# A change to a kernel

A Trainium2 kernel in Tile. Each change is traced through the code before it is run; then its result is given, and at the end why.

## The inputs

From the reference program:

~~~python
D_MODEL = 1024
BATCH = 1
SEQ = 1024
DEPTH = 2
DN_HEADS = 8
DN_DK = 64
DN_DV = 64
DN_CONV = 5
DN_CHUNK = 64
ATTN_HEADS = 8
ATTN_KV_HEADS = 2
ATTN_GROUP = ATTN_HEADS // ATTN_KV_HEADS
ATTN_HD = 64
WINDOW = 128
ATTN_BLOCK = 128
ATTN_SPAN = ATTN_BLOCK + 2 * WINDOW
D_FF = 4 * D_MODEL
NORM_EPS = 1e-6
DN_QK = DN_HEADS * DN_DK
DN_V = DN_HEADS * DN_DV
DN_CONV_CH = 2 * DN_QK + DN_V
ATTN_Q = ATTN_HEADS * ATTN_HD
ATTN_KV = ATTN_KV_HEADS * ATTN_HD
IN_SPLITS = (DN_QK, DN_QK, DN_V, DN_V, 4 * DN_HEADS, ATTN_Q, ATTN_KV, ATTN_KV, 2 * D_MODEL)
IN_COLS = 2 * DN_QK + 2 * DN_V + 4 * DN_HEADS + ATTN_Q + 2 * ATTN_KV + 2 * D_MODEL
kernel_name = "hybrid_gdn_swa_bidir_encoder"
_first_inputs = setup_inputs
_narrow_inputs = setup_inputs
~~~

The reference program's inputs, by name, type and shape:

~~~text
x: float32 [1, 1024, 1024]
w_in: float32 [2, 1024, 4896]
conv_w: float32 [2, 5, 1536]
a_log: float32 [2, 2, 8]
dt_bias: float32 [2, 2, 8]
dn_norm_w: float32 [2, 64]
attn_sink: float32 [2, 8]
w_up_a: float32 [2, 512, 1024]
w_up_b: float32 [2, 512, 1024]
w_out: float32 [2, 1024, 1024]
norm_mix_pre: float32 [2, 1024]
norm_mix_post: float32 [2, 1024]
norm_mlp_pre: float32 [2, 1024]
norm_mlp_post: float32 [2, 1024]
w_mlp_in: float32 [2, 1024, 4096]
w_mlp_out: float32 [2, 4096, 1024]
~~~

## The kernel

This version passes the check below. Parts that the changes do not touch are left out, as marked.

~~~python
import numpy as np
from contextlib import ExitStack
import concourse.bass as bass
import concourse.tile as tile
from concourse import mybir
from concourse._compat import with_exitstack
F32 = mybir.dt.float32
F32R = mybir.dt.float32r
BF16 = mybir.dt.bfloat16
AF = mybir.ActivationFunctionType
ALU = mybir.AluOpType
AX = mybir.AxisListType.X
PSUM = bass.MemoryType.PSUM
P = 128
S = 1024
D = 1024
NT = S // P
DEPTH = 2
NH = 8
NPAIR = 4
DFF = 4096
EPS = 1e-6
NEG = -1.0e4
MASKED = -1.0e30
PAIR_STEP = 2
PAIR_AT = (-2, 0, 2, 2, 4, 5)
# ... lines 27 to 33 stand in the diff
C_DQ, C_DK, C_DV, C_DZ, C_GT, C_AQ, C_AK, C_AV, C_GA, C_GB = (
    0, 512, 1024, 1536, 2048, 2080, 2592, 2720, 2848, 3872)
def shape_constants():
    m = np.arange(P)[:, None]
    j = np.arange(P)[None, :]
    same = (m // 64) == (j // 64)
    m0, m1 = m < 64, m >= 64
    j0, j1 = j < 64, j >= 64
    one = lambda c: c.astype(np.float32)
    mats = [
        one(same & (m <= j)),
        one(same & (m >= j)),
        one(m <= j),
# ... lines 47 to 54 left out
    tri = np.stack(mats, axis=1)
# ... lines 56 to 59 left out
    ident = np.eye(P, dtype=np.float32)
    return ident, tri.astype(np.float32), bias.astype(np.float32)
@with_exitstack
def trunk(ctx, tc, x, w_in, conv_w, a_log, dt_bias, dn_norm_w, attn_sink, w_up_a, w_up_b, w_out,
# ... lines 64 to 66 left out
    V, A, G, T, SY = nc.vector, nc.scalar, nc.gpsimd, nc.tensor, nc.sync
    pool = lambda name, bufs=1, **k: tc.tile_pool(name=name, bufs=bufs, reuse_waits="tile", **k)
    def tap(name, ap):
        if taps is not None and name in taps:
            SY.dma_start(taps[name], ap)
    cst = ctx.enter_context(tc.tile_pool(name="cst", bufs=1))
# ... lines 73 to 81 left out
    def ps_mm(name, tag=None):
        if tag is None:
            tag = mm_tags[mm_n[0] % len(mm_tags)]
            mm_n[0] += 1
        return psm.tile([P, 512], F32, tag=tag, bufs=1 if tag == "d" else 2, name=name)
    def ps_ax(name, tag=None):
        if tag is None:
            tag = ("a", "b", "a", "b", "c")[ax_n[0] % 5]
            ax_n[0] += 1
        return psx.tile([P, 512], F32, tag=tag, bufs=1 if tag == "c" else 2, name=name)
    ident = cst.tile([P, P], F32, name="ident")
    SY.dma_start(ident, c_ident)
    mhalf = cst.tile([P, 16], F32, name="mhalf")
    V.memset(mhalf, -0.5)
    cw = cst.tile([P, 12, 2 * 5], F32, name="cw")
    nsink = cst.tile([P, 2, NH], F32, name="nsink")
    dnw = cst.tile([P, 2, 64], F32, name="dnw")
    dtb = cst.tile([P, 2, 16], F32, name="dtb")
    rate = cst.tile([P, 2, 16], F32, name="rate")
    def params():
        SY.dma_start(nsink, attn_sink.partition_broadcast(P))
        SY.dma_start(dnw, dn_norm_w.partition_broadcast(P))
        SY.dma_start(dtb, dt_bias.rearrange("l d h -> l (d h)").partition_broadcast(P))
        SY.dma_start(rate, a_log.rearrange("l d h -> l (d h)").partition_broadcast(P))
# ... lines 106 to 111 stand in the diff
            V.tensor_tensor(dst_lo, src, dst_hi, ALU.subtract)
        else:
            A.activation(dst_hi, src, AF.Copy, scale=scale)
            V.scalar_tensor_tensor(dst_lo, src, scale, dst_hi, ALU.mult, ALU.subtract)
    def weight_unit(wp, src, kk, n, name, tag="whl", scale=None):
        st = wp.tile([P, 1024], F32, tag="st", bufs=3, name="st_" + name)
        SY.dma_start(st[:, :kk * n].rearrange("p (k n) -> p k n", n=n), src)
        w = wp.tile([P, 2, 1024], F32R, tag=tag, bufs=5, name="w_" + name)
        split(w[:, 0, :kk * n], w[:, 1, :kk * n], st[:, :kk * n], scale)
# ... lines 121 to 135 stand in the diff
        ss = pl.tile([P, 1], F32, tag="nss", bufs=2, name="nss")
        A.activation(xn, xt, AF.Square, accum_out=ss)
        r = rstd_of(pl, ss, 1, 1.0 / D, "n")
        V.scalar_tensor_tensor(xn, xt, r[:, 0:1], wrow, ALU.mult, ALU.mult)
        dst = halves[t // 4]
        c0 = (t % 4) * P
        for q in range(2):
            ps = ps_ax("ps_nT")
            for k in range(4):
                T.transpose(ps[:, k * P:(k + 1) * P], xn[:, (4 * q + k) * P:(4 * q + k + 1) * P], ident)
            pv = ps.rearrange("p (k n) -> p k n", n=P)
            split(dst[:, 0, 4 * q:4 * q + 4, c0:c0 + P], dst[:, 1, 4 * q:4 * q + 4, c0:c0 + P], pv)
    def wrow_tile(pl, src, name):
        w = pl.tile([P, D], F32, tag="wrow", bufs=2, name=name)
        SY.dma_start(w, src.partition_broadcast(P))
# ... lines 151 to 153 left out
    for l in range(depth):
        last_layer = l == depth - 1
        dr = lambda shape, name, dt=F32: tc.dram_tile(shape, dt, name=f"{name}_{l}")
        Zd = dr([S, 512], "Zd")
        TMd = [dr([NPAIR, NT, P, P], f"TM{j}") for j in range(2)]
        GR = [dr([2, NT, NH, P], f"GR{k}") for k in range(2)]
        LKd = [dr([NT, P, NPAIR, 512], f"LK{d}") for d in range(2)]
        XDd = [[dr([64, 32, 32], f"XD{p}{d}") for d in range(2)] for p in range(NPAIR)]
        YDd = [[dr([64, 32, 32], f"YD{p}{d}") for d in range(2)] for p in range(NPAIR)]
        Yd = [dr([NPAIR, NT, P, P], f"Y{d}") for d in range(2)]
        Vvd = dr([NPAIR, NT, P, P], "Vv")
        OBd = [[dr([4, P, 2 * P], f"OB{kv}{hf}") for hf in range(2)] for kv in range(2)]
        TGd = [[dr([P, S], f"TG{g}{c}") for c in range(8)] for g in range(2)]
        MBd = [dr([P, S], f"MB{c}") for c in range(8)]
# ... lines 168 to 170 left out
        with pool(f"W12_{l}") as wp:
            wp_bufs = dict(tag="whl")
            dec = wp.tile([P, 2, NPAIR, NT], F32, name="dec")
            def traced_unit(loads, width, name):
                st = wp.tile([P, 1024], F32, tag="st", bufs=2, name="st_" + name)
                for o, n, src in loads:
                    SY.dma_start(st[:, :width].rearrange("p (k n) -> p k n", n=n[0])[:, :, o:o + n[1]], src)
                w = wp.tile([P, 2, 1024], F32R, tag="whl", bufs=3, name="w_" + name)
# ... lines 179 to 219 left out
            with pool(f"P1_{l}") as p1, ExitStack() as outer, ExitStack() as inner:
# ... lines 221 to 227 left out
                KDt = p1.tile([P, 2, NPAIR, NT, 2], F32, name="KDt")
# ... lines 229 to 272 left out
                for t, ps in formB("zB"):
                    z_out(ps, 176, 336, t)
                    A.copy(gsb[:, t, :], ps[:, 176:208])
                    pv = ps[:, 208:336].rearrange("p (a d) -> p a d", d=64)
                    split(Vs[:, t, :, 0, :], Vs[:, t, :, 1, :], pv)
                def key_unit():
                    hi, lo = win_unit("ak")
                    for hf in range(2):
                        ps = formA(hi, lo, hf, "ps_ak")
                        cs = slice(512 * hf, 512 * hf + 512)
# ... lines 283 to 302 left out
                if l == 0:
# ... lines 304 to 309 left out
                    V.tensor_scalar(cw, pc[:, :120].rearrange("p (c k) -> p c k", k=10), 0.5, None, ALU.mult)
# ... lines 311 to 314 left out
                dsd = pa.tile([P, 1024], F32, tag="c4", bufs=C4_BUFS, name="dsd")
                tri = [tri_a[:, m] for m in range(8)] + [dsc[:, 0:P], dsc[:, P:2 * P]]
                y, ab, sp = (dsc[:, 256 * i:256 * (i + 1)].rearrange("p (t c) -> p t c", c=32) for i in (1, 2, 3))
                Gt = dsd[:, 0:128].rearrange("p (d t h) -> p d t h", d=2, t=NT)
                LBt = dsd[:, 128:256].rearrange("p (d t h) -> p d t h", d=2, t=NT)
                GLt = dsd[:, 256:512]
                GRt = dsd[:, 512:768]
                V.tensor_tensor(y[:, :, 0:16], gsb[:, :, 0:16],
                                dtb[:, l].unsqueeze(1).to_broadcast([P, NT, 16]), ALU.add)
                V.tensor_scalar(y[:, :, 16:32], gsb[:, :, 16:32], -1.0, None, ALU.mult)
                V.scalar_tensor_tensor(ab, y, -1.0, y, ALU.mult, ALU.max)
                A.activation(ab, ab, AF.Exp, scale=-1.0)
                A.activation(ab, ab, AF.Ln, bias=1.0)
                V.scalar_tensor_tensor(sp, y, 0.0, ab, ALU.max, ALU.add)
                for d in range(2):
                    V.tensor_tensor(Gt[:, d], sp[:, :, 8 * d:8 * d + 8],
                                    rate[:, l, 8 * d:8 * d + 8].unsqueeze(1).to_broadcast([P, NT, 8]), ALU.mult)
                    V.tensor_scalar(LBt[:, d], sp[:, :, 16 + 8 * d:24 + 8 * d], -1.0, None, ALU.mult)
                V.tensor_scalar(Gt, Gt, -1.0, None, ALU.mult)
                pg = ps_ax("ps_g")
                for kind in range(2):
                    for d in range(2):
                        T.matmul(pg[:, (2 * kind + d) * 64:(2 * kind + d + 1) * 64], lhsT=tri[2 * kind + d],
                                 rhs=Gt[:, d].rearrange("p t h -> p (t h)"), start=True, stop=True)
                A.copy(GLt, pg[:, :256])
                pr = ps_ax("ps_gr")
                for kind in range(2):
                    T.transpose(pr[:, kind * P:(kind + 1) * P], GLt[:, kind * P:(kind + 1) * P], ident)
                A.copy(GRt, pr[:, :256])
                for kind in range(2):
                    SY.dma_start(GR[kind].rearrange("d t h i -> (d t h) i"), GRt[:, kind * P:(kind + 1) * P])
                pcs = ps_ax("ps_c")
                for d in range(2):
                    gv = Gt[:, d].rearrange("p t h -> p (t h)")
                    lb = LBt[:, d].rearrange("p t (r h) -> p t r h", h=2)
                    for m in range(3):
                        sl = slice((3 * d + m) * 64, (3 * d + m + 1) * 64)
                        lhs = tri[4 + 2 * d + m] if m < 2 else tri[8 + d]
                        T.matmul(pcs[:, sl], lhsT=lhs, rhs=gv, start=True, stop=True)
                        src = pcs[:, sl].rearrange("p (t r h) -> p t r h", t=NT, h=2)
# ... lines 355 to 360 stand in the diff
                        ps = formA(hi, lo, hf, "ps_gt")
                        tg_ = p1.tile([P, 512], F32, tag="ev", bufs=2, name="tg")
                        A.activation(tg_, ps, AF.Tanh, scale=0.5)
                        SY.dma_start(TGd[g][c][:, 512 * hf:512 * hf + 512], tg_)
                        yield
                def conv_tile(c, name):
                    hi, lo = win_unit(name)
                    pad = pa.tile([P, S + 4], F32, tag="pad", bufs=2, name="pad")
                    G.memset(pad[:, 0:2], 0.0)
                    G.memset(pad[:, S + 2:S + 4], 0.0)
                    for hf in range(2):
                        ps = formA(hi, lo, hf, "ps_cv")
                        A.copy(pad[:, 2 + 512 * hf:2 + 512 * (hf + 1)], ps)
                    cv = pa.tile([P, S], F32, tag="c4", bufs=C4_BUFS, name="cv")
                    wv = cw[:, c, 5 * l:5 * l + 5]
                    A.activation(cv, pad[:, 0:S], AF.Copy, scale=wv[:, 0:1])
                    for j in range(1, 5):
                        V.scalar_tensor_tensor(cv, pad[:, j:j + S], wv[:, j:j + 1], cv, ALU.mult, ALU.add)
                    th = pa.tile([P, S], F32, tag="c4", bufs=C4_BUFS, name="th")
                    A.activation(th, cv, AF.Tanh)
                    V.scalar_tensor_tensor(th, th, 1.0, cv, ALU.add, ALU.mult)
# ... lines 382 to 386 left out
                def attn_scores(kv, qb):
                    s0, s1 = max(0, qb - 1), min(NT, qb + 2)
                    w = (s1 - s0) * P
                    b0 = (s0 - qb + 1) * P
                    qs_ = slice(qb * P, qb * P + P)
                    ks_ = slice(s0 * P, s1 * P)
# ... lines 393 to 396 left out
                    for g in range(4):
                        ps = ps_ax("ps_s", "a")
                        T.matmul(ps[:, :w], lhsT=Qk[:, g, qs_], rhs=Kk[kv][:, 0, ks_], start=True, stop=False)
                        T.matmul(ps[:, :w], lhsT=Qk[:, g, qs_], rhs=Kk[kv][:, 1, ks_], start=False, stop=True)
                        sc = pa.tile([P, 3 * P], F32, tag="sc", bufs=SC_BUFS, name="sc")
                        V.tensor_tensor_reduce(out=sc[:, :w], in0=ps[:, :w], in1=biasb[:, b0:b0 + w],
                                               op0=ALU.add, op1=ALU.max, scale=0.125 * 2.0 ** -(4 * kv + g + 1), scalar=-3.0e38,
# ... lines 404 to 418 left out
                def attn_out(kv, qb, scs):
# ... lines 420 to 422 left out
                    pv = ps_ax("ps_pv", "c")
# ... lines 424 to 444 left out
                def attention(kv):
                    prev = None
                    for qb in range(NT):
                        scs = None
                        for r_ in attn_scores(kv, qb):
                            scs = r_
                            yield
                        if prev is not None:
                            yield from attn_out(*prev)
                        prev = (kv, qb, scs)
                    yield from attn_out(*prev)
                def conv_unit(nm):
                    j, p = "qkv".index(nm[1]), int(nm[2])
                    th = conv_tile(4 * j + p, nm)
                    tm = pa.tile([P, NT, P], F32, tag="c4", bufs=C4_BUFS, name="tm")
                    for q in range(2):
                        ps = ps_mm("ps_tm", "d")
                        for k in range(4):
                            T.transpose(ps[:, k * P:(k + 1) * P], th[:, (4 * q + k) * P:(4 * q + k + 1) * P], ident)
                        tq = tm[:, 4 * q:4 * q + 4, :]
                        A.copy(tq, ps.rearrange("p (t c) -> p t c", c=P))
                        if j == 2:
                            continue
                        sq = pa.tile([P, 512], F32, tag="sq", bufs=1, name="sq")
                        A.activation(sq, ps, AF.Square)
                        ss = pa.tile([P, 8], F32, tag="l2s", bufs=2, name="l2s")
                        V.tensor_reduce(ss, sq.rearrange("p (g d) -> p g d", d=64), op=ALU.add, axis=AX)
                        r = rstd_of(pa, ss, 8, 1.0, "l2")
                        if j == 0:
                            V.tensor_scalar(r, r, 0.125, None, ALU.mult)
                        tq = tq.rearrange("p t (h d) -> p (t h) d", d=64)
                        V.tensor_tensor(tq, tq, r.unsqueeze(2).to_broadcast([P, 8, 64]), ALU.mult)
                    SY.dma_start((TMd[j][p] if j < 2 else Vvd[p]).rearrange("t p c -> p t c"), tm)
                def dense(units):
                    for nm, _ in units:
                        if nm[0] == "a":
                            yield from query_unit(int(nm[2]))
                        else:
                            conv_unit(nm)
                            yield
                mm_tags[:] = ["m"]
                drain(dense(queries[:2]))
                weave(attention(0), dense(convs[:6]), each=(ATT_EACH, 1))
                drain(dense(queries[2:]))
                weave(attention(1), dense(convs[6:]), each=(ATT_EACH, 1))
# ... lines 490 to 496 stand in the diff
                def pair_load(p):
                    for j in (1, 0):
                        tms[p, j] = p1b.tile([P, NT, P], F32, tag="tm", bufs=TM_BUFS, name="tm")
                        SY.dma_start(tms[p, j], TMd[j][p].rearrange("t p c -> p t c"))
                pair_load(0)
                la_slots = [ct[:, 0:1024], ct[:, 1024:2048]]
                la_n = [0]
                Xt = ct[:, 2048:3072].rearrange("p (j i) -> p j i", i=32)
                Lraw = p1b.tile([P, 32, 32], F32, name="Lraw")
                Lxs = [ct[:, 3072:4096].rearrange("p (j i) -> p j i", i=32), p1b.tile([P, 32, 32], F32, name="Lx1")]
                Xis = [ct[:, 4096:5120].rearrange("p (i c) -> p i c", c=32), p1b.tile([P, 32, 32], F32, name="Xi1")]
                tmpx = ct[:, 5120:5376]
                Yts = [ct[:, 5376:6400].rearrange("p (a i) -> p a i", i=64),
# ... lines 510 to 514 left out
                def pair_prep(p):
                    KQ = KQs[p]
                    for q in range(2):
                        for j, tm in enumerate((tms[p, 1], tms[p, 0])):
                            ps = ps_ax("ps_kq")
                            for k in range(4):
                                T.transpose(ps[:, k * P:(k + 1) * P], tm[:, 4 * q + k, :], ident)
                            A.copy(KQ[:, 4 * q:4 * q + 4, j, :], ps.rearrange("p (t c) -> p t c", c=P))
                    for tg in range(4):
                        ts_ = slice(2 * tg, 2 * tg + 2)
                        es = []
                        for d in range(2):
                            g2 = p1b.tile([P, 4, P], F32, tag="gcb", bufs=4, name="g2")
                            SY.dma_start(g2, GR[0][d, ts_, 2 * p:2 * p + 2, :].partition_broadcast(P))
                            for ih in range(2):
                                gv = g2[:, :, 64 * ih:64 * ih + 64]
                                cv_ = Ct[:, d, ih, p, ts_].rearrange("p t h -> p (t h)")
                                G.tensor_tensor(gv, gv, cv_.unsqueeze(2).to_broadcast([P, 4, 64]), ALU.add)
                            sg = 1 if d == 0 else -1
                            G.affine_select(out=g2, in_=g2, pattern=[[0, 4], [sg, P]], compare_op=ALU.is_ge,
                                            fill=NEG, base=0, channel_multiplier=-sg)
                            A.activation(g2, g2, AF.Exp)
                            es.append(g2)
                        las = []
                        for d in range(2):
                            las.append(la_slots[la_n[0] % 2].rearrange("p (t h a i) -> p t h a i", t=2, h=2, a=2))
                            la_n[0] += 1
                        for h in range(2):
                            hs = slice(64 * h, 64 * h + 64)
# ... lines 544 to 555 left out
                def pair_gather(p):
                    Lx, Xi = Lxs[p % 2], Xis[p % 2]
                    for d in range(2):
                        for b in range(4):
                            src = LKd[d][:, 32 * b:32 * b + 32, p, :].rearrange(
# ... lines 561 to 597 left out
                def pair_merge(p):
                    for d in range(2):
                        Yt, Xs, O32, Psb = Yts[d], Xss[d], O32s[d], Psbs[d]
                        pp_ = ps_ax("ps_P")
                        py_ = ps_ax("ps_Y")
                        ppv = pp_.rearrange("p (a i) -> p a i", i=32)
                        pyv = py_.rearrange("p (a i) -> p a i", i=32)
                        for c in range(2):
                            bx, by = 2 * c + d, 2 * c + 1 - d
                            rx, ry = slice(32 * bx, 32 * bx + 32), slice(32 * by, 32 * by + 32)
                            for a in range(16):
                                T.matmul(ppv[ry, a, :], lhsT=O32[rx, a, :], rhs=Xs[rx, a, :], start=True, stop=True)
                            A.activation(Psb[ry], ppv[ry], AF.Copy, scale=-1.0)
                        for c in range(2):
                            bx, by = 2 * c + d, 2 * c + 1 - d
                            rx, ry = slice(32 * bx, 32 * bx + 32), slice(32 * by, 32 * by + 32)
                            cy = 32 * (by % 2)
                            for a in range(16):
                                T.matmul(pyv[rx, a, :], lhsT=Psb[ry, a, :], rhs=Yt[ry, a, cy:cy + 32],
                                         start=True, stop=True)
                            V.tensor_copy(Yt[rx, :, cy:cy + 32], pyv[rx])
                        for h in range(2):
                            SY.dma_start(Yd[d][p, :, :, 64 * h:64 * h + 64].rearrange("t p i -> p t i"),
                                         Yt[:, 8 * h:8 * h + 8, :])
                todo = []
                for p in range(NPAIR):
                    for fn, at in zip((pair_load, pair_prep, pair_gather, pair_inverse, pair_fetch, pair_merge), PAIR_AT):
                        if (fn, p) != (pair_load, 0):
                            todo.append((PAIR_STEP * p + at, p, fn))
                todo.sort(key=lambda e: e[:2])
                for i, (nm, _) in enumerate(gates[:-2]):
                    while todo and todo[0][0] <= i:
                        _, p, fn = todo.pop(0)
                        fn(p)
                    drain(gate_unit(int(nm[1]), int(nm[2])))
                for hf in range(2):
                    for nm, _ in gates[-2:]:
                        drain(gate_unit(int(nm[1]), int(nm[2]), (hf,)))
                for _, p, fn in todo:
                    fn(p)
                inner.close()
                p2 = inner.enter_context(pool(f"P2_{l}"))
# ... lines 640 to 796 stand in the diff
                mT = [act_tile(1, "mT0"), act_tile(2, "mT1")]
                for c2_ in range(4):
                    w_ = up_unit(f"ua{c2_}")
                    for cc in range(2):
                        c = 2 * c2_ + cc
                        for hf in range(2):
                            ps = up_mm(w_, cc, oaT, hf, "ps_ua")
                            ta = p3.tile([P, 512], F32, tag="ta", bufs=6, name="ta")
                            SY.dma_start(ta, TGd[0][c][:, 512 * hf:512 * hf + 512])
                            mb = p3.tile([P, 512], F32, tag="mb", bufs=6, name="mb")
                            SY.dma_start(mb, MBd[c][:, 512 * hf:512 * hf + 512])
                            V.scalar_tensor_tensor(ta, ta, 1.0, ps, ALU.add, ALU.mult)
                            G.tensor_tensor(ta, ta, mb, ALU.add)
                            split(mT[hf][:, 0, c, :], mT[hf][:, 1, c, :], ta, 0.5)
        with pool(f"W45_{l}") as wp:
            h2T = [None, None]
            with pool(f"P4_{l}") as p4:
# ... lines 814 to 816 left out
                for hf in range(2):
                    h2T[hf] = act_tile(hf, f"h2T{hf}")
                    mos = [p4.tile([P, D], F32, tag="mo", bufs=5, name="mo") for _ in range(4)]
                    sss = [p4.tile([P, 2], F32, tag="mss", bufs=6, name="mss") for _ in range(4)]
                    for ch in range(2):
                        units = [weight_unit(wp, wo[:, 2 * u:2 * u + 2, 512 * ch:512 * ch + 512], 2, 512, f"wo{u}")
                                 for u in range(4)]
                        for tq in range(4):
                            t = 4 * hf + tq
                            ps = ps_mm("ps_wo")
                            for k in range(8):
                                uh, ul = units[k // 2]
                                mm3(ps, mT[hf][:, 0, k, tq * P:(tq + 1) * P], mT[hf][:, 1, k, tq * P:(tq + 1) * P],
# ... lines 830 to 833 left out
                            A.activation(jk, ps, AF.Square, accum_out=sss[tq][:, ch:ch + 1])
                            if ch == 1:
                                finish_rows(tc, nc, p4, t, mos[tq], sss[tq], wpost, wpre, x_src, X1d, h2T,
                                            rstd_of, norm_to_T)
            with pool(f"P5_{l}") as p5:
                acc = block(2, [P, NT, D], F32, "acc")
                w1v = w_mlp_in[l].rearrange("(k p) f -> p k f", p=P)
                NG = DFF // 256
                def mlp_in(fs):
                    us, ws = [], []
                    for f in fs:
                        ws.append(weight_unit(wp, w1v[:, :, f * P:(f + 1) * P], 8, P, f"w1_{f}"))
                        us.append(p5.tile([P, 2, S], F32R, tag="u", bufs=4, name="u"))
# ... lines 847 to 862 left out
                def mlp_out(g, us):
# ... lines 864 to 868 left out
                    for t in range(NT):
                        for ch in range(2):
                            cs = slice(512 * ch, 512 * ch + 512)
# ... lines 872 to 885 left out
                def mlp_finish(t):
# ... lines 887 to 890 left out
                    ss = p5.tile([P, 1], F32, tag="fss", bufs=2, name="fss")
# ... lines 892 to 902 left out
                first = mlp_in(range(4))
# ... lines 904 to 909 left out
def drain(g):
    for _ in g:
        pass
def weave(*gens, each):
    gens = [[g, n] for g, n in zip(gens, each)]
    while gens:
        for e in list(gens):
            for _ in range(e[1]):
                if next(e[0], StopIteration) is StopIteration:
                    gens.remove(e)
                    break
def finish_rows(tc, nc, pl, t, mo, ss2, wpost, wpre, x_src, x_dst, halves, rstd_of, norm_to_T):
    V, SY = nc.vector, nc.sync
    xt = pl.tile([P, D], F32, tag="xt", bufs=2, name="xt4")
    SY.dma_start(xt, x_src[t * P:(t + 1) * P, :])
    ss = pl.tile([P, 1], F32, tag="ms1", bufs=2, name="ms1")
# ... lines 926 to 934 left out
def kernel(**inputs):
# ... lines 936 to 942 left out
    def add(name, a):
        arrays[f"in_{name}_dram"] = a
        args.append(nc.dram_tensor(f"in_{name}_dram", a.shape, _mybir.dt.from_np(a.dtype), kind="ExternalInput").ap())
# ... lines 946 to 949 left out
    for i, (shape, dtype) in enumerate(_OUTS):
        dt = _mybir.dt.from_np(_np.dtype(dtype))
        args.append(nc.dram_tensor(f"out_{i}_dram", shape, dt, kind="ExternalOutput").ap())
# ... lines 953 to 957 left out
~~~

## The check

Each version is built for the chip and then run in the instruction-level simulator with its race detector on. The run must end, and the outputs must be finite and agree with the reference within bounds. A version can fail by a data race, a semaphore race, a deadlock, NaN or inf, wrong values, a read of memory that it has not written, or a refusal by the build. The simulator fills memory that was never written with NaN and refuses most reads of bytes that still belong to an earlier tile. Tile gives a tile its slot at its first write; tiles of one tag take their slots in the order in which the code first writes them, while other ready work may be reordered; a deadlock over slots is found when the kernel is built.

## Change 1, to the kernel above

~~~diff
--- before.py
+++ after.py
@@ -27,7 +27,10 @@
 TM_BUFS = 2
 KQ_BUFS = 2
 ATT_EACH = 6
-UP_EACH = 12
+FILL = (8, 0, 0, 1, 3, 2, 1)
+TB_BUFS = 3
+T2_BUFS = 3
+VN_BUFS = 2
 PT_BUFS = 2
 C4_BUFS = 5
 SC_BUFS = 8
@@ -106,6 +109,13 @@
         V.tensor_scalar(nsink, nsink, -1.0, None, ALU.mult)
         V.tensor_scalar(dnw, dnw, 0.5, None, ALU.mult)
         A.activation(rate, rate, AF.Exp)
+    class InOrder:
+        def __init__(self, eng):
+            self.eng = eng
+        def __getattr__(self, op):
+            f = getattr(self.eng, op)
+            return lambda *a, **k: tc.keep_in_program_order(f(*a, **k))
+    Vo, Ao, Go, To, SYo = (InOrder(e) for e in (V, A, G, T, SY))
     def split(dst_hi, dst_lo, src, scale=None):
         if scale is None:
             A.copy(dst_hi, src)
@@ -121,15 +131,15 @@
         hi = w[:, 0, :kk * n].rearrange("p (k n) -> p k n", n=n)
         lo = w[:, 1, :kk * n].rearrange("p (k n) -> p k n", n=n)
         return hi, lo
-    def mm3(o, lh, ll, rh, rl, first, last):
-        T.matmul(o, lhsT=lh, rhs=rh, start=first, stop=False)
-        T.matmul(o, lhsT=lh, rhs=rl, start=False, stop=False)
-        T.matmul(o, lhsT=ll, rhs=rh, start=False, stop=last)
-    def rstd_of(pl, ss, n, inv, tagp, post=None):
+    def mm3(o, lh, ll, rh, rl, first, last, eng=T):
+        eng.matmul(o, lhsT=lh, rhs=rh, start=first, stop=False)
+        eng.matmul(o, lhsT=lh, rhs=rl, start=False, stop=False)
+        eng.matmul(o, lhsT=ll, rhs=rh, start=False, stop=last)
+    def rstd_of(pl, ss, n, inv, tagp, engines=(V, G)):
         ms = pl.tile([P, n], F32, tag=tagp + "ms", bufs=2, name=tagp + "ms")
-        V.tensor_scalar(ms, ss, inv, EPS, ALU.mult, ALU.add)
+        engines[0].tensor_scalar(ms, ss, inv, EPS, ALU.mult, ALU.add)
         r = pl.tile([P, n], F32, tag=tagp + "rs", bufs=2, name=tagp + "rs")
-        G.tensor_tensor(r, ms, mhalf[:, :n], ALU.pow)
+        engines[1].tensor_tensor(r, ms, mhalf[:, :n], ALU.pow)
         return r
     def norm_to_T(pl, xt, wrow, halves, t, tag, tagb):
         xn = pl.tile([P, D], F32, tag=tag, bufs=tagb, name="xn")
@@ -355,6 +365,13 @@
                         dst = (Ct[:, d, m] if m < 2 else KDt[:, d]).rearrange("p r t h -> p t r h")
                         V.tensor_tensor(dst, src, lb, ALU.add)
                 A.activation(KDt, KDt, AF.Exp)
+                pd = ps_ax("ps_dec")
+                for m in (2, 8):
+                    T.matmul(pd[:, 0:P], lhsT=tri[m], rhs=dsd[:, 0:P], start=(m == 2), stop=(m == 8))
+                for h in range(2):
+                    src = pd[64 * h:64 * h + 64, 0:P].rearrange("p (d t r h) -> p d t r h", d=2, t=NT, h=2)[..., h]
+                    for d in range(2):
+                        A.activation(dec[64 * h:64 * h + 64, d].rearrange("p r t -> p t r"), src[:, d], AF.Exp)
                 def gate_unit(g, c, halves=(0, 1)):
                     hi, lo = win_unit(f"g{g}{c}")
                     for hf in halves:
@@ -490,7 +507,8 @@
                 mm_tags[:] = ["m", "m", "d"]
                 inner.close()
                 pk = outer.enter_context(pool(f"PK_{l}"))
-                KQs = [pk.tile([P, NT, 2, P], F32, name=f"KQ{p}") for p in range(NPAIR)]
+                KQall = pk.tile([P, NPAIR, NT, 2, P], F32, name="KQ")
+                KQs = [KQall[:, p] for p in range(NPAIR)]
                 p1b = inner.enter_context(pool(f"P1b_{l}"))
                 ct = block(2, [P, 8192], F32, f"ct_{l}")
                 tms = {}
@@ -640,157 +658,223 @@
                 obT = block(0, [P, 2, 4, S], F32R, "obT")
                 cb = block(1, [P, 8192], F32, f"cb_{l}")
                 ca = block(2, [P, 8192], F32, f"ca_{l}")
-                slots = [cb[:, 0:4096], cb[:, 4096:8192], ca[:, 0:4096]]
-                oacc = ca[:, 4096:8192].rearrange("p (t c) -> p t c", c=512)
+                slots = [c[:, 0:6144] for c in (ca, cb)]
+                oaccs = [c[:, 6144:8192].rearrange("p (t c) -> p t c", c=512) for c in (ca, cb)]
                 for hf in range(2):
                     for kv in range(2):
                         for q in range(2):
-                            ob = p2.tile([P, 512], F32, tag="t2", bufs=3, name="ob")
+                            ob = p2.tile([P, 512], F32, tag="tb", bufs=TB_BUFS, name="ob")
                             SY.dma_start(ob.rearrange("p (b c) -> p b c", b=2),
                                          OBd[kv][hf][2 * q:2 * q + 2].rearrange("b p c -> p b c"))
                             c0 = 512 * hf + 256 * q
                             dst = [obT[:, h, 2 * kv:2 * kv + 2, c0:c0 + 256].rearrange("p a (b i) -> p b a i", i=P)
                                    for h in range(2)]
                             split(dst[0], dst[1], ob.rearrange("p (b a i) -> p b a i", b=2, a=2))
-                Sbd = [p2.tile([P, 2, NPAIR, P], F32, name=f"Sbd{i}") for i in range(2)]
-                for i in range(2):
-                    G.memset(Sbd[i], 0.0)
+                St = p2.tile([P, 2, NPAIR, 64], F32, name="St")
+                G.memset(St, 0.0)
+                hss = [slice(0, 64), slice(64, 128)]
+                heads = [(p, h) for p in range(NPAIR) for h in range(2)]
+                oacc = lambda t: oaccs[t // 4][:, t % 4, :]
+                rows = lambda x: x.rearrange("r p c -> p r c")
+                tile_of = lambda step, d: step if d == 0 else NT - 1 - step
+                seen, kqes = set(), {}
                 def finish_o(t):
-                    o = oacc[:, t, :]
+                    o = oacc(t)
                     ov = o.rearrange("p (h c) -> p h c", c=64)
-                    zs = p2.tile([P, 512], F32, tag="t2", bufs=3, name="zs")
-                    SY.dma_start(zs, Zd[t * P:(t + 1) * P, :])
-                    sq = p2.tile([P, 512], F32, tag="t2", bufs=3, name="osq")
-                    A.activation(sq, o, AF.Square)
+                    zs = p2.tile([P, 512], F32, tag="t2", bufs=T2_BUFS, name="zs")
+                    SYo.dma_start(zs, Zd[t * P:(t + 1) * P, :])
+                    sq = p2.tile([P, 512], F32, tag="t2", bufs=T2_BUFS, name="osq")
+                    Ao.activation(sq, o, AF.Square)
+                    yield
                     ss = p2.tile([P, NH], F32, tag="oss", bufs=2, name="oss")
-                    V.tensor_reduce(ss, sq.rearrange("p (h c) -> p h c", c=64), op=ALU.add, axis=AX)
-                    r = rstd_of(p2, ss, NH, 1.0 / 64, "o")
-                    V.tensor_tensor(ov, ov, r.unsqueeze(2).to_broadcast([P, NH, 64]), ALU.mult)
-                    V.tensor_tensor(o, o, zs, ALU.mult)
-                seen = set()
-                def load_step(n):
-                    step, d = n // 2, n % 2
-                    t = step if d == 0 else NT - 1 - step
-                    sl_ = slots[n % 3]
-                    rows = lambda x: x.rearrange("r p c -> p r c")
-                    o, views = 0, {}
-                    eg = p2.tile([P, NPAIR, P], F32, tag="eg", bufs=2, name="eg")
-                    for h in range(2):
-                        SY.dma_start(eg[64 * h:64 * h + 64], GR[1][d, t].rearrange("(r h) i -> h r i", h=2)[h].partition_broadcast(64))
-                    for nm, w_, src in (("kb", 384, None), ("v", 128, rows(Vvd[:, t])),
-                                        ("y", 128, rows(Yd[d][:, t]))):
-                        views[nm] = sl_[:, o:o + 4 * w_].rearrange("p (r c) -> p r c", c=w_)
-                        o += 4 * w_
-                        if src is not None:
-                            SY.dma_start(views[nm], src)
-                    A.activation(eg, eg, AF.Exp)
-                    V.tensor_copy(dec[:, d, :, t], eg[:, :, P - 1 if d == 0 else 0])
-                    kb = views["kb"]
-                    for p in range(NPAIR):
-                        G.tensor_tensor(kb[:, p, 0:256].rearrange("p (a i) -> p a i", a=2), KQs[p][:, t],
-                                        eg[:, p].unsqueeze(1).to_broadcast([P, 2, P]), ALU.mult)
-                    kd = kb[:, :, 256:384]
-                    SY.dma_start(kd, TMd[1][:, t].rearrange("r p c -> p r c"))
-                    kd = kd.rearrange("p r (h c) -> p r h c", h=2)
-                    G.tensor_tensor(kd, kd, KDt[:, d, :, t].unsqueeze(3).to_broadcast([P, NPAIR, 2, 64]), ALU.mult)
+                    Vo.tensor_reduce(ss, sq.rearrange("p (h c) -> p h c", c=64), op=ALU.add, axis=AX)
+                    r = rstd_of(p2, ss, NH, 1.0 / 64, "o", (Vo, Go))
+                    Go.tensor_tensor(o, o, zs, ALU.mult)
+                    yield
+                    Vo.tensor_tensor(ov, ov, r.unsqueeze(2).to_broadcast([P, NH, 64]), ALU.mult)
+                def blocks(step):
+                    b = slots[step % 2].rearrange("p (d x) -> p d x", d=2)
+                    part = lambda o, n, c: b[:, :, o:o + n].rearrange("p d (r c) -> p d r c", c=c)
+                    return part(0, 512, P), part(512, 512, P), part(1024, 512, P), part(1536, 512, 64), part(2048, 1024, P)
+                def load_step(step, d):
+                    t = tile_of(step, d)
+                    v, y, kd, l10, at = (x[:, d] for x in blocks(step))
                     lk = LKd[d][t].rearrange("p r (h a i) -> p (r h) a i", h=2, a=2)
                     lc = 64 - 64 * d
-                    views["l"] = sl_[:, o:o + 512].rearrange("p (r i) -> p r i", i=64)
-                    SY.dma_start(views["l"], lk[:, :, 0, lc:lc + 64])
-                    o += 512
-                    views["a"] = sl_[:, o:o + 1024].rearrange("p (r i) -> p r i", i=P)
-                    SY.dma_start(views["a"], lk[:, :, 1, :])
-                    return views
-                loaded = {}
-                def scan_step(n):
-                    for m in range(n, min(n + 2, 2 * NT)):
-                        if m not in loaded:
-                            loaded[m] = load_step(m)
-                    step, d = n // 2, n % 2
-                    t = step if d == 0 else NT - 1 - step
-                    vw = loaded.pop(n)
-                    kb, vv, yv, l10, at = vw["kb"], vw["v"], vw["y"], vw["l"], vw["a"]
-                    sb, sn = Sbd[step % 2][:, d], Sbd[(step + 1) % 2][:, d]
-                    f, s = (slice(0, 64), slice(64, 128)) if d == 0 else (slice(64, 128), slice(0, 64))
-                    hss = [slice(0, 64), slice(64, 128)]
-                    pr = ps_ax("ps_scR")
-                    pv = ps_ax("ps_scV")
-                    R = pr.rearrange("p (r c) -> p r c", c=P)
-                    Vp = pv.rearrange("p (r c) -> p r c", c=P)
-                    SU = pv[:, 0:256].rearrange("p (r c) -> p r c", c=64)
-                    rs = p2.tile([P, NPAIR, P], F32, tag="rs", bufs=2, name="rs")
-                    vn = p2.tile([P, NPAIR, P], F32, tag="vn", bufs=2, name="vn")
+                    eg = p2.tile([P, NPAIR, P], F32, tag="eg", bufs=2, name="eg")
+                    SYo.dma_start(v, rows(Vvd[:, t]))
+                    for h in range(2):
+                        SYo.dma_start(eg[64 * h:64 * h + 64],
+                                      GR[1][d, t].rearrange("(r h) i -> h r i", h=2)[h].partition_broadcast(64))
+                    SYo.dma_start(y, rows(Yd[d][:, t]))
+                    SYo.dma_start(l10, lk[:, :, 0, lc:lc + 64])
+                    SYo.dma_start(kd, TMd[1][:, t].rearrange("r p c -> p r c"))
+                    SYo.dma_start(at, lk[:, :, 1, :])
+                    kqes[step, d] = eg
+                def prep_step(step, d):
+                    t, eg = tile_of(step, d), kqes[step, d]
+                    kqe = p2.tile([P, NPAIR, 2, P], F32, tag="kqe", bufs=2, name="kqe")
+                    Ao.activation(eg, eg, AF.Exp)
+                    Go.tensor_tensor(kqe, KQall[:, :, t], eg.unsqueeze(2).to_broadcast([P, NPAIR, 2, P]), ALU.mult)
+                    kd = blocks(step)[2][:, d].rearrange("p r (h c) -> p r h c", h=2)
+                    Go.tensor_tensor(kd, kd, KDt[:, d, :, t].unsqueeze(3).to_broadcast([P, NPAIR, 2, 64]), ALU.mult)
+                    kqes[step, d] = kqe
+                def scan_step(step):
                     last = step == NT - 1
-                    for p in range(NPAIR):
-                        T.matmul(R[:, p], lhsT=kb[:, p, 0:128], rhs=sb[:, p], start=True, stop=True)
+                    sb = sn = St
+                    ts_ = [tile_of(step, d) for d in range(2)]
+                    kqe = [kqes.pop((step, d)) for d in range(2)]
+                    vv, yv, kd, l10, at = blocks(step)
+                    halves = [(hss[0], hss[1]), (hss[1], hss[0])]
+                    R, VP, O = [], [], []
+                    for h in range(2):
+                        R.append(ps_ax("ps_scR", "a").rearrange("p (d r c) -> p d r c", d=2, c=64))
+                        VP.append(ps_ax("ps_scV", "b"))
+                    Vp = [x.rearrange("p (h r c) -> p h r c", h=2, c=64) for x in VP]
+                    SU = [x[:, 0:256].rearrange("p (r c) -> p r c", c=64) for x in VP]
+                    rs = p2.tile([P, 2, 2, NPAIR, 64], F32, tag="rs", bufs=1, name="rs")
+                    vn = p2.tile([P, 2, 2, NPAIR, 64], F32, tag="vn", bufs=VN_BUFS, name="vn")
+                    if step > 0:
+                        for d in range(2):
+                            for p, h in heads:
+                                To.matmul(R[h][:, d, p], lhsT=kqe[d][hss[h], p, 0, :], rhs=sb[hss[h], d, p],
+                                          start=True, stop=True)
+                        for h in range(2):
+                            Vo.tensor_tensor(rs[:, h], vv[:, :, :, hss[h]], R[h], ALU.subtract)
+                    else:
+                        for h in range(2):
+                            Vo.tensor_copy(rs[:, h], vv[:, :, :, hss[h]])
+                    yield
+                    for p, h in heads:
+                        for d, (f, s) in enumerate(halves):
+                            To.matmul(Vp[d][f, h, p], lhsT=yv[f, d, p, hss[h]], rhs=rs[f, h, d, p], start=True, stop=True)
+                    for d, (f, s) in enumerate(halves):
+                        Ao.copy(vn[f, :, d], Vp[d][f])
+                    yield
+                    O.append(ps_ax("ps_scO", "c").rearrange("p (d r c) -> p d r c", d=2, c=64))
+                    O.append(ps_mm("ps_scO", "d").rearrange("p (d r c) -> p d r c", d=2, c=64))
+                    if step > 0:
+                        for d in range(2):
+                            for p, h in heads:
+                                To.matmul(O[h][:, d, p], lhsT=kqe[d][hss[h], p, 1, :], rhs=sb[hss[h], d, p],
+                                          start=True, stop=False)
                     if not last:
-                        V.tensor_tensor(sn, sb, dec[:, d, :, t].unsqueeze(2).to_broadcast([P, NPAIR, P]), ALU.mult)
-                    V.tensor_tensor(rs, vv, R, ALU.subtract)
+                        for d in range(2):
+                            Go.tensor_tensor(sn[:, d], sb[:, d],
+                                             dec[:, d, :, ts_[d]].unsqueeze(2).to_broadcast([P, NPAIR, 64]), ALU.mult)
                     yield
-                    for part, first in ((f, True), (s, False)):
-                        if not first:
-                            for p in range(NPAIR):
-                                for h, hs in enumerate(hss):
-                                    T.matmul(R[s, p, hs], lhsT=l10[f, 2 * p + h, :], rhs=vn[f, p, hs],
-                                             start=True, stop=True)
-                            V.tensor_tensor(rs[s], rs[s], R[s], ALU.subtract)
-                            yield
-                        for p in range(NPAIR):
-                            for h, hs in enumerate(hss):
-                                T.matmul(Vp[part, p, hs], lhsT=yv[part, p, hs], rhs=rs[part, p, hs],
-                                         start=True, stop=True)
-                        A.copy(vn[part], Vp[part])
-                        yield
+                    for p, h in heads:
+                        for d, (f, s) in enumerate(halves):
+                            To.matmul(Vp[d][s, h, p], lhsT=l10[f, d, 2 * p + h, :], rhs=vn[f, h, d, p], start=True, stop=True)
+                    for d, (f, s) in enumerate(halves):
+                        Vo.tensor_tensor(rs[s, :, d], rs[s, :, d], Vp[d][s], ALU.subtract)
+                    yield
+                    for p, h in heads:
+                        for d, (f, s) in enumerate(halves):
+                            To.matmul(Vp[d][s, h, p], lhsT=yv[s, d, p, hss[h]], rhs=rs[s, h, d, p], start=True, stop=True)
+                    for d, (f, s) in enumerate(halves):
+                        Ao.copy(vn[s, :, d], Vp[d][s])
+                    yield
                     if not last:
-                        for p in range(NPAIR):
-                            for h, hs in enumerate(hss):
-                                T.matmul(SU[hs, p], lhsT=kb[:, p, 256 + 64 * h:320 + 64 * h], rhs=vn[:, p, hs],
-                                         start=True, stop=True)
-                        for h, hs in enumerate(hss):
-                            V.tensor_tensor(sn[hs, :, hs], sn[hs, :, hs], SU[hs], ALU.add)
-                    for p in range(NPAIR):
-                        T.matmul(R[:, p], lhsT=kb[:, p, 128:256], rhs=sb[:, p], start=True, stop=False)
-                        for h, hs in enumerate(hss):
-                            T.matmul(R[:, p, hs], lhsT=at[:, 2 * p + h, :], rhs=vn[:, p, hs], start=False,
-                                     stop=(h == 1))
-                    od = oacc[:, t, :]
-                    if t in seen:
-                        V.tensor_tensor(od, pr, od, ALU.add)
-                        finish_o(t)
-                    else:
-                        A.copy(od, pr)
-                    seen.add(t)
+                        for d in range(2):
+                            for p, h in heads:
+                                To.matmul(SU[d][hss[h], p], lhsT=kd[:, d, p, hss[h]], rhs=vn[:, h, d, p],
+                                          start=True, stop=True)
+                            Vo.tensor_tensor(sn[:, d], sn[:, d], SU[d], ALU.add)
                     yield
-                def scan():
-                    for n in range(2 * NT):
-                        yield from scan_step(n)
+                    for d in range(2):
+                        t = ts_[d]
+                        for p, h in heads:
+                            To.matmul(O[h][:, d, p], lhsT=at[:, d, 2 * p + h, :], rhs=vn[:, h, d, p],
+                                      start=(step == 0), stop=True)
+                        od = oacc(t).rearrange("p (r h c) -> p h r c", h=2, c=64)
+                        for h in range(2):
+                            if t in seen:
+                                Vo.tensor_tensor(od[:, h], O[h][:, d], od[:, h], ALU.add)
+                            else:
+                                Ao.copy(od[:, h], O[h][:, d])
+                        seen.add(t)
                 def up_unit(name):
                     return unit(name).rearrange("p a (k n) -> p a k n", n=256)
-                def up_mm(w_, cc, src, hf, name):
-                    ps = ps_mm(name)
+                def up_steps(w_, cc, src, hf, name, eng=T):
+                    ps = ps_mm(name, "m")
+                    cs, hs = slice(cc * P, (cc + 1) * P), slice(512 * hf, 512 * hf + 512)
                     for k in range(4):
-                        cs = slice(cc * P, (cc + 1) * P)
-                        hs = slice(512 * hf, 512 * hf + 512)
-                        mm3(ps, w_[:, 0, k, cs], w_[:, 1, k, cs], src[:, 0, k, hs], src[:, 1, k, hs], k == 0, k == 3)
+                        mm3(ps, w_[:, 0, k, cs], w_[:, 1, k, cs], src[:, 0, k, hs], src[:, 1, k, hs], k == 0, k == 3, eng)
+                        yield ps
+                def up_mm(*a):
+                    *_, ps = up_steps(*a)
                     return ps
                 def upb():
-                    for c2_ in range(4):
-                        w_ = up_unit(f"ub{c2_}")
-                        for cc in range(2):
-                            c = 2 * c2_ + cc
-                            for hf in range(2):
-                                ps = up_mm(w_, cc, obT, hf, "ps_ub")
-                                tb = p2.tile([P, 512], F32, tag="t2", bufs=3, name="tb")
-                                SY.dma_start(tb, TGd[1][c][:, 512 * hf:512 * hf + 512])
-                                V.scalar_tensor_tensor(tb, tb, 1.0, ps, ALU.add, ALU.mult)
-                                SY.dma_start(MBd[c][:, 512 * hf:512 * hf + 512], tb)
+                    tbs = []
+                    def gate_load():
+                        i = len(tbs)
+                        if i < 16:
+                            tbs.append(p2.tile([P, 512], F32, tag="tb", bufs=TB_BUFS, name="tb"))
+                            SYo.dma_start(tbs[i], TGd[1][i // 2][:, 512 * (i % 2):512 * (i % 2) + 512])
+                    for _ in range(TB_BUFS - 1):
+                        gate_load()
+                    for i in range(16):
+                        c, hf = i // 2, i % 2
+                        w_ = up_unit(f"ub{c // 2}")
+                        for n, ps in enumerate(up_steps(w_, c % 2, obT, hf, "ps_ub", To)):
+                            if n < 3:
                                 yield
-                weave(scan(), upb(), each=(UP_EACH, 1))
+                        tb = tbs[i]
+                        Vo.scalar_tensor_tensor(tb, tb, 1.0, ps, ALU.add, ALU.mult)
+                        SYo.dma_start(MBd[c][:, 512 * hf:512 * hf + 512], tb)
+                        gate_load()
+                        yield
+                filler = upb()
+                def fill(n):
+                    for _ in range(n):
+                        next(filler, None)
+                for step in range(2):
+                    for d in range(2):
+                        load_step(step, d)
+                        if step == 0:
+                            prep_step(step, d)
+                fill(FILL[0])
+                prev, fin = None, []
+                for step in range(NT):
+                    cur = scan_step(step)
+                    next(cur)
+                    if prev is not None:
+                        drain(prev)
+                        if step + 1 < NT:
+                            load_step(step + 1, 0), load_step(step + 1, 1)
+                        if step - 1 >= NT // 2:
+                            fin = [finish_o(tile_of(step - 1, e)) for e in range(2)]
+                            for g in fin:
+                                next(g)
+                    fill(FILL[1])
+                    next(cur), fill(FILL[2])
+                    next(cur), fill(FILL[3])
+                    if step + 1 < NT:
+                        prep_step(step + 1, 0), prep_step(step + 1, 1)
+                    next(cur)
+                    for g in fin:
+                        next(g)
+                    fill(FILL[4])
+                    next(cur), fill(FILL[5])
+                    next(cur)
+                    for g in fin:
+                        drain(g)
+                    fin = []
+                    fill(FILL[6])
+                    prev = cur
+                drain(prev)
+                fin = [finish_o(tile_of(NT - 1, e)) for e in range(2)]
+                for g in fin:
+                    next(g)
+                drain(filler)
+                for g in fin:
+                    drain(g)
                 oaT = block(0, [P, 2, 4, S], F32R, "oaT")
                 for t in (3, 4, 2, 5, 1, 6, 0, 7):
                     ps = ps_ax("ps_oT")
                     for k in range(4):
-                        T.transpose(ps[:, k * P:(k + 1) * P], oacc[:, t, k * P:(k + 1) * P], ident)
+                        T.transpose(ps[:, k * P:(k + 1) * P], oacc(t)[:, k * P:(k + 1) * P], ident)
                     split(oaT[:, 0, :, t * P:(t + 1) * P], oaT[:, 1, :, t * P:(t + 1) * P],
                           ps.rearrange("p (k i) -> p k i", i=P))
             with pool(f"P3_{l}", side="right") as p3:
~~~

### Trace

1. Hunks in order.
- Constants: `FILL`, `TB_BUFS = 3`, `T2_BUFS = 3`, `VN_BUFS = 2` replace `UP_EACH`.
- `InOrder` wraps each engine, so every instruction issued through `Vo, Ao, Go, To, SYo` passes `tc.keep_in_program_order`.
- `mm3` and `rstd_of` take engine arguments.
- `dec` is now formed in P1 from a PSUM tile `pd`, not per step from `eg`.
- `KQall` merges the four KQ tiles.
- P2 is rewritten. Both directions run in one step, there is a single in-place state `St`, `slots` and `oaccs` lie in `ca`/`cb`, and PSUM tags a, b, c, d are named explicitly. SBUF tags are St, tb, t2, eg, kqe, rs, vn, oss, oms, ors. The upward product runs as `filler`.

2. `dec`. `dsd[:, 0:P]` holds `Gt` as (d t h), 2·8·8 = 128 columns, and the view `(d t r h)` with h=2 splits the last 8 into 4·2. Two matmuls use `start=(m == 2), stop=(m == 8)` over the same 128 columns, one group in the bank. The six-way loop writes `dec[64h:64h+64, d]` for every p, t, d before P2 opens. Do `tri[2]` and `tri[8]` sum to the whole-chunk decay? The mask lists are partly left out, so that stays unjudged.

3. Slot layout. `slots` are columns 0:6144 of `ca` and `cb`. `blocks` halves that into 3072 per direction: 512+512+512+512+1024 = 3072, and each part reshapes exactly. `oaccs` hold 2048 = 4·512 columns, and `oacc(t)` picks by `t // 4`. Nothing overlaps. Step s+1 reuses the slot of step s-1, and its loads are traced after `drain(prev)`, which contains the last read of `at` for s-1. Tile tracks those accesses.

4. State. At step 0, `if step > 0` skips reads of `St`, and the R tiles are never written or read. `Go.tensor_tensor(sn[:, d], sb[:, d], dec...)` scales the zeroed `St`. In later steps the O matmuls that read `sb` are traced before the decay in the same phase, and R is read in phase 1, so reusing one buffer keeps the right values. `SU[d]` overlays columns 0:256 of `VP[d]`, whose last reader `Ao.copy(vn[s, :, d], Vp[d][s])` is earlier in program order. The dependency is tracked and the overlay is sound.

5. PSUM tags. Per step: two "a", two "b", one "c", one "d". In step s+1 the R matmuls come before the drain of step s, but they use tag a, whose step-s tiles were read in phase 1. O of step s is drained before O of step s+1 starts at phase 3. The filler uses only "m" with two buffers. No circle appears there.

6. Tag tb. `TB_BUFS - 1` = 2 loads start ahead. After the store of tile i, `gate_load` starts tile i+2, which takes the slot of tile i-1, already stored by an earlier trip. Trip 0: tiles 0 and 1 present, tile 2 loaded. Trip 15: the guard `i < 16` stops it. This runs through.

7. Tag t2, with three slots. Its users are now `zs` and `sq` in `finish_o`. The first finishers appear where `step - 1 >= NT // 2`, so at step 5: `fin = [finish_o(tile_of(4, e)) for e in range(2)]`, and `for g in fin: next(g)`. The first next of g0 traces `SYo.dma_start(zs...)` and `Ao.activation(sq, o, AF.Square)`, and g1 does the same. First writes in order: zs0, sq0, zs1, sq1. That is four tiles against three slots, so sq1 must take a slot freed by one of the other three.

8. What frees one? sq0 is released after `Vo.tensor_reduce(ss, sq...)` of g0; zs0 and zs1 after `Go.tensor_tensor(o, o, zs, ALU.mult)`. All of these sit beyond the first `yield`, in the second `next(g)`.

9. Where does the second next stand? In the loop, after the fin start: `next(cur)` runs to yield 2 (f-half Vp matmuls, `Ao.copy(vn[f, :, d], Vp[d][f])`), `next(cur)` to yield 3 (O, decay), the prep, and `next(cur)` to yield 4 (l10 matmuls, `Vo.tensor_tensor(rs[s, :, d], rs[s, :, d], Vp[d][s], ALU.subtract)`). Only then does `for g in fin: next(g)` trace the reduce.

10. Could the scheduler pull the reduce forward? It is a `Vo` instruction and so is the subtract, so the reduce stays behind it. The subtract needs `To.matmul(Vp[d][s, h, p], lhsT=l10[f...], rhs=vn[f, h, d, p])`, which needs `Ao.copy(vn[f, :, d], ...)`. That copy is an `Ao` instruction traced after `Ao.activation(sq1)`, so it stays behind sq1. The circle: sq1 waits for a slot from the reduce on sq0; the reduce stands behind the subtract; the subtract needs the l10 product; that product needs the vn copy; the copy stands behind sq1. The `Go` releases are no way out: `Go.tensor_tensor(o, o, zs)` of g0 stands behind `Go` pow, which needs the `Vo` mean, which needs that same reduce. Any choice of freed slot leads back to sq1. This assumes `tc.keep_in_program_order` holds the marked instructions of one engine in traced order, which its name and the wrapper say; its body is not printed.

11. Does the tail fare better? After the loop, only the filler's `To`, `Vo` and `SYo` work lies between the two halves of `finish_o`, and none of it needs an `Ao` instruction, so the last pair would pass. Steps 5, 6 and 7 each hold the circle.

12. The O groups. At step > 0, `To.matmul(O[h][:, d, p], ..., start=True, stop=False)` opens eight column groups in one bank, and the closing `at` matmuls with `start=(step == 0)` come phases later. By the Trainium skill's PSUM page, a first matmul clears the written bits of the whole 2 KiB bank in the quadrants it writes. So after the eighth start, only the columns of d=1, p=3 keep their bits, and the other seven `at` products would overwrite the state term. On a chip that would be finite but wrong output, a second fault, reached only in a run.

13. Operands. `rs`/`Vp` and `od`/`O` each put one PSUM input on the vector engine, and `Go` touches only SBUF (`St`, `kqe`, `kd`, `o`). Legal.

14. Weighing. Two faults: the t2 slot circle, present on every schedule once the ordered wrappers bind and found while the kernel is built, and the cleared written bits, which show only in a run. The build comes first. The forecast is a deadlock over the slots of tag t2, with the sq1 write of step 5 as the first stuck instruction.

Verdict before the run: it deadlocks (chance of passing: 5 in 100).

### Result

The version deadlocked.

~~~text
DeadlockException: Deadlock detected!
Tile w_ua1_7436 (needed by I-7437, InstTensorCopy from kernel.py::121) is waiting for a slot of tag 'whl' of pool 'W12_0' (bufs=3); all of that tag's slots are held by w_ua0_7003, w_ub2_6321, w_ub3_6610.
Tile st_ua3_8045 (needed by I-8046, InstDMACopy from kernel.py::187) is waiting for a slot of tag 'st' of pool 'W12_0' (bufs=2); all of that tag's slots are held by st_ua1_7434, st_ua2_7956.
Tile osq_7312 (needed by I-7313, InstActivation from kernel.py::117) is waiting for a slot of tag 't2' of pool 'P2_0' (bufs=3); all of that tag's slots are held by osq_7308, zs_7306, zs_7310.
Tile eg_7510 (needed by I-7512, InstDMACopy from kernel.py::117) is waiting for a slot of tag 'eg' (without tag= or offset=, a tile's tag is its name) of pool 'P2_0' (bufs=2); all of that tag's slots are held by eg_7290, eg_7298.
If the tiles on a line above must be live at the same time, raise bufs= for their tag or give some of them another tag.
  line 1037, in kernel: with _tile.TileContext(nc, schedule_with_timeline_sim=True) as tc:
~~~

## Trying a fix

Steps 7 to 10 hold: osq_7312 is sq1, and zs_7306, osq_7308, zs_7310 are zs0, sq0, zs1 in the three t2 slots. The reduce must precede the first yield. Step 12 also holds; zeroed O banks without start cure it.

~~~diff
--- before.py
+++ after.py
@@ -686,7 +686,7 @@
                     sq = p2.tile([P, 512], F32, tag="t2", bufs=T2_BUFS, name="osq")
                     Ao.activation(sq, o, AF.Square)
-                    yield
                     ss = p2.tile([P, NH], F32, tag="oss", bufs=2, name="oss")
                     Vo.tensor_reduce(ss, sq.rearrange("p (h c) -> p h c", c=64), op=ALU.add, axis=AX)
+                    yield
                     r = rstd_of(p2, ss, NH, 1.0 / 64, "o", (Vo, Go))
                     Go.tensor_tensor(o, o, zs, ALU.mult)
@@ -755,8 +755,10 @@
                     O.append(ps_mm("ps_scO", "d").rearrange("p (d r c) -> p d r c", d=2, c=64))
                     if step > 0:
+                        for h in range(2):
+                            Vo.memset(O[h], 0.0)
                         for d in range(2):
                             for p, h in heads:
                                 To.matmul(O[h][:, d, p], lhsT=kqe[d][hss[h], p, 1, :], rhs=sb[hss[h], d, p],
-                                          start=True, stop=False)
+                                          start=False, stop=False)
                     if not last:
                         for d in range(2):
~~~

With the reduce of g0 traced before sq1, sq0's slot is released by work that stands ahead of sq1, so three t2 slots suffice and no space is added. The two oss slots hold one pair. On zeroed O banks a matmul without start gives the same sum whether the written bits are set or clear. The main risks are a refusal of that idiom and SBUF space or left-out lines not yet reached. Chance of passing: 77 in 100.

The patched version stopped with an error in the simulator.

~~~text
RuntimeError: I-6559: start=False matmul into ps_scO_6555 outside an open accumulation group in that PSUM bank (none started, already stopped, or the data belongs to another group): missing start=True?
~~~

### A second try, on top of the first

The t2 circle is gone; the patch for the second fault fell short. I-6559 writes ps_scO_6555 with start=False, and after the Vo.memset no group was ever started in that bank: the zeroing replaced all eight starts, and the simulator asks for an open group. Eight starts are no cure, by step 12. A repair has to open one group per O bank. Each bank takes eight state products, d 0 to 1 by p 0 to 3, then eight at products in the same order. So only d=0, p=0 may start; its clear lets the other seven overwrite their columns, and the at products add. Only d=1, p=3 of the at products may stop, since a stopped group refuses more. At step 0 each at product stays a group of its own. The copies and sums that read O now follow both directions, so none reads an open group, and the memset goes.

~~~diff
--- before.py
+++ after.py
@@ -755,10 +755,8 @@
                     O.append(ps_mm("ps_scO", "d").rearrange("p (d r c) -> p d r c", d=2, c=64))
                     if step > 0:
-                        for h in range(2):
-                            Vo.memset(O[h], 0.0)
                         for d in range(2):
                             for p, h in heads:
                                 To.matmul(O[h][:, d, p], lhsT=kqe[d][hss[h], p, 1, :], rhs=sb[hss[h], d, p],
-                                          start=False, stop=False)
+                                          start=(d == 0 and p == 0), stop=False)
                     if not last:
                         for d in range(2):
@@ -786,8 +784,9 @@
                     yield
                     for d in range(2):
-                        t = ts_[d]
                         for p, h in heads:
                             To.matmul(O[h][:, d, p], lhsT=at[:, d, 2 * p + h, :], rhs=vn[:, h, d, p],
-                                      start=(step == 0), stop=True)
+                                      start=(step == 0), stop=(step == 0 or (d == 1 and p == NPAIR - 1)))
+                    for d in range(2):
+                        t = ts_[d]
                         od = oacc(t).rearrange("p (r h c) -> p h r c", h=2, c=64)
                         for h in range(2):
~~~

Every start=False product into an O bank now falls between that bank's one start and its one stop, and the To wrapper keeps that order. The written bits then give state term plus at product in all eight column groups. No tile or byte is added. What remains is a stricter reading of the group rule for columns that the start did not itself write, or a later fault in the scan or in left-out lines, neither reached yet. Chance of passing: 80 in 100.

The patched version passed the check.

The run confirms that three `t2` slots suffice once each reduce is traced before the `yield`, and that one group per O bank from step 1 on gives right values; the patched version was not run on a chip. It cures both faults, but the hunks of the second try were not tested alone. It gives up the reduce's place after the `yield`, and the place of d=0's reads of O ahead of d=1's `at` products. "The reduce must precede" says too much: tracing the square after the `yield` also breaks the circle. "A repair has to open one group per O bank" says too much as well: issuing each column group's state product right before its `at` product, ahead of the decay of `St`, would close each group before the next one starts (not run).

## Why change 1 failed

On engines that keep traced order, a first write must not wait for a slot whose release is traced behind work that itself waits for that write. The rule follows from `InOrder`, whose wrapped call has no printed body. Before the change, `finish_o` was a plain function: each square's reduce was traced before the next `finish_o` took a slot.

The O banks have a second rule. By the Trainium skill's PSUM page a first matmul clears the written bits of its whole bank in the quadrants it writes, so groups whose products interleave in one bank and quadrant may have only one start, on the first matmul issued there, and must use disjoint columns. By the same page, zeroed data with no start on any matmul also gives right sums on trn2. The simulator refused that form in the first try, because there it wanted products without start inside an open group. Before the change each `R[:, p]` group was closed before the next one started. The eight-start form never reached a run.

On a chip. The build stops while the instructions are being ordered, so no program exists and nothing reaches a chip.

The trace in hindsight. Steps 7 to 10 decided the deadlock, and they hold.

Step 2's "six-way loop" is false: two h and two d give four activations.

Step 11's "only the filler's `To`, `Vo` and `SYo` work lies between" is false. `FILL` advances the filler 8 + 8·7 = 64 times, and 16 trips of four yields use exactly 64, so no filler work is left there; that the last pair would pass still stands (not run).

Step 12's overwritten state terms were not run, since the build stopped first. The patched version opens each O bank once per step from step 1 on.

Step 10 rested on an unprinted `keep_in_program_order`; the result supports its reading. Step 2's mask doubt rests on left-out lines, but the patched version keeps the `dec` lines unchanged and its values agree with the reference, which speaks for the masks.

To carry over. When a generator's work is interleaved with other work on order-kept engines, count the first writes per tag before its yield across all generators in flight, and check that each needed slot's release is not traced behind work that waits for the blocked write.
